# A change to a kernel

A Trainium2 kernel in raw Bass. Each change is traced through the code before it is run; then its result is given, and at the end why.

## The inputs

From the reference program:

~~~python
D_MODEL = 1024
BATCH = 1
SEQ = 512
DEPTH = 2
HEAD_DIM = 64
GRID_W = 64
MEM_LEN = 256
Q_BLOCK = 128
ROPE_THETA = 10000.0
EPS = 1e-6
NEG = -1e30
A_HEADS = 8
A_KV_HEADS = 2
B_HEADS = 8
B_KV_HEADS = 2
B_WINDOW = 128
C_HEADS = 8
C_Q_RANK = 256
C_KV_RANK = 128
C_NOPE = 64
C_ROPE = 32
C_V = 64
D_HEADS = 8
D_WIN_R = 8
D_WIN_C = 16
X_HEADS = 4
X_HEAD_DIM = 128
D_FF = -(-8 * D_MODEL // (3 * 256)) * 256
AB_SIZES = (A_HEADS * HEAD_DIM, A_KV_HEADS * HEAD_DIM, A_KV_HEADS * HEAD_DIM,
            B_HEADS * HEAD_DIM, B_KV_HEADS * HEAD_DIM, B_KV_HEADS * HEAD_DIM)
CD_SIZES = (C_Q_RANK, C_KV_RANK, C_ROPE,
            D_HEADS * HEAD_DIM, D_HEADS * HEAD_DIM, D_HEADS * HEAD_DIM)
IN_AB = sum(AB_SIZES)
IN_CD = sum(CD_SIZES)
MIX_AB = (A_HEADS + B_HEADS) * HEAD_DIM
MIX_CD = C_HEADS * C_V + D_HEADS * HEAD_DIM
DEPTH_2 = 1
N_BRANCH = 3
MIX_W = D_MODEL // 2
RWKV_HEAD = 64
RWKV_HEADS = MIX_W // RWKV_HEAD
RWKV_DECAY_RANK = 64
RWKV_A_RANK = 64
RWKV_G_RANK = 128
def setup_inputs(seed=0):
    out = dict(first_inputs(seed))
    for name, value in second_inputs(seed + 1).items():
        if name != "x":
            out[name + "_2"] = value
    return out
def setup_inputs(seed=0):
    import zlib
    import numpy as np
    out = dict(_drawn_inputs(seed))
    spreads = {}
    factors = {'g_mix': 2.736,
     'g_qa': 8.0,
     'g_ka': 8.0,
     'sink_b': 8.0,
     'g_cq': 8.0,
     'g_ckv': 5.859,
     'rpb_d': 4.681,
     'g_xq': 4.938,
     'g_mem': 3.441,
     'norm_mix_2': 3.113,
     'rw_w_up_2': 3.531,
     'rw_a0_2': 5.598,
     'rw_k_k_2': 64.0,
     'rw_k_a_2': 8.0,
     'rw_ln_w_2': 42.718,
     'rw_ln_b_2': 45.898,
     's5_a_re_2': 64.0,
     's5_a_im_2': 38.792,
     's5_b_re_2': 55.264,
     's5_b_im_2': 55.472,
     's5_c_re_2': 55.024,
     's5_c_im_2': 55.2,
     's5_log_step_2': 40.088,
     's5_b_glu_2': 64.0,
     'gla_norm_2': 7.718,
     'norm_mem_2': 8.0,
     'norm_xattn_2': 8.0,
     'norm_ffn_2': 17.846,
     'ffn_conv_b_2': 18.183,
     'norm_final_2': 7.995}
    for name, (base, spread) in spreads.items():
        noise = np.random.default_rng([zlib.crc32(name.encode()), seed]).standard_normal(out[name].shape)
        drawn = base * np.exp(spread * noise) if base else spread * noise
        out[name] = __import__('jax').numpy.asarray(drawn.astype(out[name].dtype))
    for name, factor in factors.items():
        out[name] = (out[name] * factor).astype(out[name].dtype)
    return out
~~~

## The kernel

This version passes the check below. Parts that the changes do not touch are left out, as marked.

~~~python
from contextlib import ExitStack
from dataclasses import dataclass
from typing import Any, Callable
import numpy as np
import concourse.bass as bass
from concourse import mybir
ALU = mybir.AluOpType
ACT = mybir.ActivationFunctionType
AX = mybir.AxisListType
F32 = mybir.dt.float32
P = 128
S = 512
# ... lines 13 to 19 left out
CH = 64
# ... lines 21 to 24 left out
UNIT_BLOCKS = 8
RING = 5
# ... lines 27 to 32 left out
def pack_columns(w, cols):
    w = np.concatenate([w, np.zeros((w.shape[0], 1), w.dtype)], axis=1)
    out = []
    for c in np.asarray(cols).reshape(-1, P):
        out.append(w[:, c].reshape(-1, P, P))
    return np.concatenate(out)
# ... lines 39 to 44 stand in the diff
        self.parts, self.blocks = [], 0
    def put(self, blocks):
        self.parts.append(blocks)
        self.blocks += len(blocks)
    def align(self, n):
        pad = -self.blocks % n
        if pad:
            self.put(np.zeros((pad, P, P), np.float32))
    def units(self):
# ... lines 54 to 57 left out
def seq(a, n):
    return np.arange(a, a + n)
def padded(index, width):
    out = np.full(width, -1)
    out[:len(index)] = index
    return out
def mla_tile(nope, rope):
    return np.concatenate([padded(nope, 64), padded(rope[:16], 32), padded(rope[16:], 32)])
# ... lines 66 to 77 left out
    for part in (b[:4, :k], b[:4, k:], b[4:]):
# ... lines 79 to 90 left out
def put_first_block(w, a):
    m = a['w_in_ab'][0]
    pairs = head_pairs(64, 4)
    w.put(pack_columns(m, np.concatenate([pairs, seq(512, 128), 768 + pairs, seq(1280, 128)])))
    w.align(2)
    w.put(pack_rows(m[:, np.concatenate([seq(640, 128), seq(1408, 128)])]))
    w.align(UNIT_BLOCKS)
    w.put(pack_down(a['w_out_ab'][0][np.concatenate([pairs, 512 + pairs])]))
    put_cross(w, a['w_xq'][0], a['w_xkv'][0], a['w_xo'][0])
    put_ffn(w, a['w_gate_up'][0], a['w_down'][0])
# ... lines 101 to 114 stand in the diff
    w.put(pack_down(a['w_out_cd'][0]))
    put_cross(w, a['w_xq'][1], a['w_xkv'][1], a['w_xo'][1])
# ... lines 117 to 129 left out
    up = np.concatenate([a['gla_gk_up_2'][0], np.zeros((16, 256), np.float32)])
# ... lines 131 to 153 left out
    for part in parts:
# ... lines 155 to 167 left out
    at, out = 0, {}
# ... lines 169 to 208 left out
    at, out = 0, {}
# ... lines 210 to 247 left out
class Signal:
    def __init__(self, sem):
        self.sem, self.total, self.base = sem, 0, 0
    def up(self, n=1):
        self.total += n
        return self.sem, n
    def at(self, n):
        return self.sem, self.base + n
    def now(self):
        return self.sem, self.total
SIGNALS = ['loaded', 'projected', 'freed', 'squared', 'summed', 'rooted', 'copied', 'normed', 'rotated',
# ... lines 259 to 266 left out
           'r_t', 'r_tok', 'r_tt', 'r_turned', 'r_u', 'r_u0', 'r_u0p', 'r_vb', 'r_w',
           'r_wp',
           'w_sum', 'w_p', 'w_p1', 'w_u', 'w_c', 'w_c11', 't_sum', 'd_x', 'd_freed', 's5_bt', 'conv_gate', 'conv_up',
# ... lines 270 to 272 left out
           'w_s2', 'w_s4', 'g_fin', 'x_sum', 'x_ln', 'x_root', 'prescaled', 'g_upd', 'g_st', 'g_y', 'g_add', 'g_sq', 'g_sum', 'g_ms', 'g_ln', 'g_root', 'g_gate']
SHARED = {'x_scaled': 'biasin0', 'x_kept': 'biasin1', 'x_back': 'biasin2', 'l_p': 'r_A', 'l_out': 'r_Bt', 'l_copy': 'r_G', 'c_sq': 'r_K', 'c_sum': 'r_O', 'c_ln': 'r_T', 'c_root': 'r_Tt',
# ... lines 275 to 281 stand in the diff
    while due:
        first = min(due, key=lambda d: (d[0], d[1]))
        first[0] = next(first[2], None)
        if first[0] is None:
            due.remove(first)
class S5Tables:
    LEVELS = 7
    def __init__(self, net):
        p = net.place
        self.net, self.s = net, net.s
        self.bb, self.tmp = p('s5_bbar', [P, 3, S], 82), p('s5_tmp', [P, 2, 1024], 88)
        self.er, self.ei = p('s5_er', [P, 16, P], 96), p('s5_ei', [P, 16, P], 104)
        self.bt, self.ca, self.direct = p('s5_bt', [P, 4, S], 112), p('s5_ca', [P, 3, S], 120), p('s5_direct', [P, 4, 32], 126)
        self.big = p('s5_big', [P, 4, S], 128)
        self.fac, self.small = p('s5_fac', [P, 5, 16], 140), p('s5_small', [P, 48], 140.375)
        self.init, self.end, self.turn = (p(n, [P, 2, 16], 140.625 + 0.125 * i) for i, n in enumerate(('s5_init', 's5_end', 's5_turn')))
        self.work, self.next = p('s5_work', [P, 12, 16], 81), p('s5_square', [P, 3, 16], 81.75)
    def loads(self, sync):
        for dst, src in ((self.small[:, :], self.net.s5_small_d), (self.big[:, :, :], self.net.s5_big_d)):
            sync.dma_start(dst, src).then_inc(*self.s['s5_loaded'].up(16))
    def act(self, act):
# ... lines 303 to 309 left out
        act.wait_ge(*s['copied'].at(1))
        act.activation(f[:, 0, :], t, ACT.Exp).then_inc(*s['act'].up())
        yield
        act.wait_ge(*s['copied'].at(2))
# ... lines 314 to 318 left out
        for _ in range(8):
            yield
        for j in range(5):
            act.wait_ge(*s['turned'].at(j + 1))
            out = self.bt[:, j, :] if j < 4 else self.direct[:, :, :].rearrange("p a b -> p (a b)")
            act.activation(out, self.net.ps[:, 5 - 4 * (j % 2), 0:S if j < 4 else P], ACT.Copy).then_inc(*s['s5_bt'].up())
# ... lines 325 to 333 left out
        s, ps = self.s, self.net.ps
# ... lines 335 to 342 left out
    def dve(self, dve):
        s, n = self.s, 16
        two_pi = 2.0 * np.pi
        hi = 6.28125
        mid = float(np.float32(two_pi - hi) // 2.0 ** -20 * 2.0 ** -20)
        lo = float(two_pi - hi - mid)
        magic = 12582912.0
        ar, ai, _ = (self.small[:, n * j:n * (j + 1)] for j in range(3))
# ... lines 351 to 355 left out
        tt = lambda o, a, b, op: step(dve.tensor_tensor(o, a, b, op))
        ts = lambda o, a, x, y, p, q: step(dve.tensor_scalar(o, a, x, y, p, q))
# ... lines 358 to 362 left out
        dve.tensor_tensor(t, dt, ar, ALU.mult).then_inc(*s['copied'].up())
# ... lines 364 to 369 left out
        dve.tensor_scalar(r, r, 3.1415925, -3.1415925, ALU.min, ALU.max).then_inc(*s['copied'].up())
# ... lines 371 to 393 left out
        part = lambda v: v.rearrange("p (g c) -> p g c", g=n)
# ... lines 395 to 405 left out
        sq = self.next
        dve.tensor_tensor(sq[:, 0, :], cos, cos, ALU.mult).then_inc(*s['vec'].up())
        dve.tensor_tensor(sq[:, 1, :], sin, sin, ALU.mult).then_inc(*s['vec'].up())
        dve.tensor_tensor(mag, mag, mag, ALU.mult).then_inc(*s['vec'].up())
        step(dve.tensor_tensor(sq[:, 2, :], cos, sin, ALU.mult))
        dve.tensor_tensor(pr, sq[:, 0, :], sq[:, 1, :], ALU.subtract).then_inc(*s['vec'].up())
# ... lines 412 to 427 left out
                dve.tensor_scalar(self.ca[:, 1, :], self.ca[:, 0, :], -1.0, None, ALU.mult).then_inc(*s['vec'].up())
            yield
        sq = self.next
# ... lines 431 to 436 left out
            dve.tensor_tensor(new_re, re, c, ALU.mult).then_inc(*s['vec'].up())
            step(dve.tensor_tensor(x, im, d, ALU.mult))
            dve.tensor_tensor(new_re, new_re, x, ALU.subtract).then_inc(*s['vec'].up())
            if k == 6:
                yield
            dve.tensor_tensor(new_im, re, d, ALU.mult).then_inc(*s['vec'].up())
            step(dve.tensor_tensor(y, im, c, ALU.mult))
            step(dve.tensor_tensor(new_im, new_im, y, ALU.add))
            dve.tensor_tensor(sq[:, 0, :], pr, pr, ALU.mult).then_inc(*s['vec'].up())
            dve.tensor_tensor(sq[:, 1, :], pi, pi, ALU.mult).then_inc(*s['vec'].up())
            step(dve.tensor_tensor(sq[:, 2, :], pr, pi, ALU.mult))
            dve.tensor_tensor(pr, sq[:, 0, :], sq[:, 1, :], ALU.subtract).then_inc(*s['vec'].up())
# ... lines 449 to 451 left out
class PairBuffers:
    def __init__(self, net):
        spots = [32, 34, 36, 38, 42, 44, 46, 48, 132, 134, 136]
        t = [net.place(f'pair{j}', [P, S], kb) for j, kb in enumerate(spots)]
        self.cum = self.T = t[0]
        self.dif = self.Tt = t[1]
        self.e1 = self.mt = t[2]
        self.e0 = self.A = t[3]
        self.ei = self.G = t[4]
        self.kk = self.Bt = t[5]
        self.sq = t[6]
        self.O = [t[6], t[10]]
        self.kp = self.K = t[7]
        self.u = self.mv = t[8]
        self.ms = self.lt = t[9]
        self.atok = net.place('pair_atok', [P, 4, P], 138)
# ... lines 468 to 470 left out
class Down:
    PAIRS = DT // 2
    def __init__(self, net, top, bottom, kb, gain=None, second=None, banks=None, heads=None, ready=None, ends=False):
        p, tag, half = net.place, net.names, top.shape[1]
        net.names += 1
        self.net, self.s, self.top, self.bottom, self.gain, self.second = net, net.s, top, bottom, gain, second
        self.banks, self.heads, self.ready = banks, heads, ready
        self.w_ahead, self.t_ahead = 1 if banks or heads or ready else 0, 1 if banks else 0
        self.filled, self.ends, self.x_ready = 0, ends, None
        self.chunks = [slice(k, min(k + 4, half)) for k in range(0, half, 4)]
        self.ts, self.sums = p(f'hid_sums{tag}', [P, 3, half, 256], kb[0]), p(f'd_sums{tag}', [P, 2, 4, S], kb[1])
        self.u, self.v = p(f'd_u2{tag}', [P, 256], kb[2]), p(f'd_u3{tag}', [P, 256], kb[2] + 1)
        self.xsq = p(f'd_xsq{tag}', [P, 2, S], kb[3])
        self.last_sums = p(f'd_last{tag}', [P, 4, S], kb[4]) if ends else None
        net.align(UNIT_BLOCKS)
        self.first = net.block_at // UNIT_BLOCKS
    def done(self, q, n):
        return (len(self.chunks) + 3) * q + len(self.chunks) - 1 + n
# ... lines 489 to 501 left out
        net, lo = self.net, slice(0, 256)
        if step == 1:
            net.await_units(pe, self.first, 0)
        top, _ = net.pair_units(self.first, 0)
# ... lines 506 to 515 left out
        net, s, ts, sums, first, n_chunks = self.net, self.s, self.ts, self.sums, self.first, len(self.chunks)
        top_x, bottom_x = self.top, self.bottom
        lo, hi = slice(0, 256), slice(256, 512)
# ... lines 519 to 568 left out
        net.block_at = (first + 2 * n_chunks * self.PAIRS) * UNIT_BLOCKS
        net.unit = first + 2 * n_chunks * self.PAIRS - 1
    LAST_AT = {1: (4, 0), 6: (4, 1), 7: (5, 0), 2: (6, 0), 4: (6, 1), 5: (1, 0), 3: (7, 0)}
    def last_region(self, name):
        bank, j = self.LAST_AT[name]
        return self.net.ps[:, bank, 256 * j:256 * j + 256]
    def last_pair_pe(self, pe, banks):
        net, s, ts, first, chunks = self.net, self.s, self.ts, self.first, self.chunks
        lo, hi, q, ones, ps = slice(0, 256), slice(256, 512), self.PAIRS - 1, net.c('ones'), net.ps
        base, ends = q * len(chunks), len(chunks) - 1
        block_of = lambda w, k: w[:, k * P:(k + 1) * P]
# ... lines 580 to 613 left out
    def last_pair_dve(self, dve, banks, gain, ms, w):
        net, s, u, v, done, q = self.net, self.s, self.u, self.v, self.done, self.PAIRS - 1
        lo, hi, m, at = slice(0, 256), slice(256, 512), 2 * self.PAIRS - 2, self.last_region
        def add(t, part, y, signal='vec'):
# ... lines 618 to 624 left out
            dve.tensor_scalar(ms[:, part], net.ps[:, banks[n], part], 1.0 / D, EPS, ALU.mult, ALU.add).then_inc(*s['vec'].up())
# ... lines 626 to 629 left out
        dve.tensor_copy(u[:, :], at(1)).then_inc(*s['vec'].up())
        add(m, lo, at(1))
        dve.wait_ge(*s['vec'].now())
        dve.tensor_tensor(u[:, :], u[:, :], at(6), ALU.add).then_inc(*s['vec'].up())
# ... lines 634 to 636 left out
        dve.tensor_tensor(v[:, :], u[:, :], at(7), ALU.add).then_inc(*s['vec'].up())
# ... lines 638 to 665 left out
        net = self.net
# ... lines 667 to 669 left out
        net, s, m = self.net, self.s, DT - 2
        lo, hi = slice(0, 256), slice(256, 512)
# ... lines 672 to 690 left out
    def weight_sums(self, dve, g):
        net, s, n_chunks = self.net, self.s, len(self.chunks)
        if 2 <= g < n_chunks * self.PAIRS - self.ends:
            q, c = divmod(g - 2, n_chunks)
            dve.wait_ge(*s['w_p'].at(self.done(q, 4) if c == n_chunks - 1 else self.done(q, 0) - (n_chunks - 2) + c))
        net.await_units(dve, self.first, g)
        top, bottom = net.pair_units(self.first, g)
        c = self.chunks[g % n_chunks]
        net.sum_weights(dve, top, bottom, self.sums_of(g), c.stop - c.start, s['w_sum'])
    def rhs_sums(self, dve, c):
        k, x, y, ts, lo, hi = self.chunks[c], self.top, self.bottom, self.ts, slice(0, 256), slice(256, 512)
        self.net.sum_rhs(dve, [x[:, k, lo], x[:, k, hi], y[:, k, lo], y[:, k, hi]],
                         [x[:, k, hi], ts[:, 0, k, :], ts[:, 1, k, :], ts[:, 2, k, :]], self.s['t_sum'])
    def dve(self, dve, between=None):
        net, s, n_chunks = self.net, self.s, len(self.chunks)
        u, v, xsq, region, done = self.u, self.v, self.xsq, self.region, self.done
        lo, hi = slice(0, 256), slice(256, 512)
# ... lines 708 to 718 left out
        def combine(q):
# ... lines 720 to 724 left out
            dve.wait_ge(*s['w_p'].at(done(q, 1)))
            dve.tensor_copy(u[:, :], region(q, 0)).then_inc(*s['vec'].up())
# ... lines 727 to 730 left out
            dve.tensor_tensor(u[:, :], u[:, :], region(q, 1), ALU.add).then_inc(*s['vec'].up())
            dve.wait_ge(*s['w_p'].at(done(q, 2)))
            dve.wait_ge(*s['vec'].now())
            dve.tensor_tensor(v[:, :], u[:, :], region(q, 2), ALU.add).then_inc(*s['vec'].up())
# ... lines 735 to 740 left out
            dve.wait_ge(*s['w_p'].at(done(q, 3)))
# ... lines 742 to 744 left out
            dve.wait_ge(*s['w_p'].at(done(q, 4)))
            xt = net.x[:, m, hi]
            dve.tensor_tensor(xt, xt, region(q, 6), ALU.add).then_inc(*s['d_freed'].up())
# ... lines 748 to 760 left out
                    dve.tensor_scalar(net.root[:, :], net.sumsq[:, :], self.second(0), None, ALU.mult).then_inc(*s['vec'].up())
# ... lines 762 to 771 left out
    def act(self, act, between=None):
        net, s = self.net, self.s
        for m in range(DT):
# ... lines 775 to 778 left out
            act.wait_ge(*s['d_freed'].at(m // 2 + 1))
# ... lines 780 to 782 left out
            act.activation(self.xsq[:, m % 2, :] if m else net.sumsq[:, :], net.x[:, m, :],
# ... lines 784 to 789 stand in the diff
        self.net, self.s, self.ps = net, net.s, net.ps
        self.ys, self.low, self.merged, self.sg, self.tmp, self.g = ys, low, merged, sg, tmp, g
        self.gate_rw, self.y_rw = gate_rw, y_rw
        self.s1, self.s2, self.s3 = (t[:, :] for t in sums)
        self.pairs, self.units = self.BOTH + self.GATES, []
        self.items = ([('pair', p) for p in range(self.BOTH)] + [('rest', 0)] + [('g', i) for i in range(4)]
                      + [('pair', p) for p in range(self.BOTH, self.pairs)] + [('last', i) for i in range(DT)])
    def gates_until(self, kind):
        return self.BOTH + 4 if kind == 'g' else self.pairs + 4
# ... lines 799 to 825 left out
    def branch_pe(self, pe, b, due):
        s, net = self.s, self.net
        side = net.contract_steps(pe, self.ps[:, 6, :], net.tiles(self.ys[b // DT]), s['f_branch'])
# ... lines 829 to 835 left out
    def pair_pe(self, pe, p, due):
        s, net = self.s, self.net
        steps, late, own = due
        both = p < self.BOTH
        yield steps[0]
        net.align(UNIT_BLOCKS)
        unit = net.block_at // UNIT_BLOCKS
        self.units.append(unit)
        t_of = lambda j, k: net.h_sums[:, j, k, :] if j else net.h[:, k, 256:512]
        side = net.two_steps(pe, p, unit, [self.s1, self.s2, self.s3, self.s2], t_of, (5, 7), 2 if late else 0)
# ... lines 846 to 863 left out
    def pe(self, pe):
        s, net = self.s, self.net
        for (kind, i), due in zip(self.items, self.due):
# ... lines 867 to 870 left out
            elif kind == 'g':
                yield due[0]
                if i == 0:
                    pe.wait_ge(*s['w_c11'].at(self.BOTH))
                if i < 2:
                    pe.wait_ge(*s['w_c'].at(2 * self.BOTH))
# ... lines 877 to 879 left out
            else:
                if i == 0:
                    self.last_unit = net.block_at // UNIT_BLOCKS
                side = net.contract_steps(pe, self.ps[:, self.last_bank(i), :], net.tiles(self.y_rw), s['f_branch'])
# ... lines 884 to 897 left out
    def act(self, act):
        s = self.s
        for (kind, i), due in zip(self.items, self.due):
            if kind == 'pair':
                steps, out = due[0], self.target(i)
# ... lines 903 to 929 left out
    def pair_sums(self, dve, p, part):
        s, net = self.s, self.net
        u = self.units[p]
        top, bottom = net.ring[:, u % RING, :], net.ring[:, (u + 1) % RING, :]
        a11, a12, a21, a22 = top[:, 0:512], top[:, 512:1024], bottom[:, 0:512], bottom[:, 512:1024]
# ... lines 935 to 939 left out
            dve.tensor_tensor(self.s1, a21, a22, ALU.add).then_inc(*s['vec'].up())
            self.s1_made = s['vec'].now()
            dve.tensor_tensor(self.s3, a11, a21, ALU.subtract).then_inc(*s['vec'].up())
# ... lines 943 to 946 left out
            dve.tensor_tensor(self.s2, self.s1, a11, ALU.subtract).then_inc(*s['w_s2'].up())
        else:
            dve.wait_ge(*s['w_s2'].at(p + 1))
            dve.tensor_tensor(self.s2, a12, self.s2, ALU.subtract).then_inc(*s['w_s4'].up())
    def dve(self, dve):
        s, ps, lo, hi = self.s, self.ps, slice(0, 256), slice(256, 512)
        yield 1
        for part in range(2):
# ... lines 955 to 965 left out
                dve.tensor_copy(a_hi, ps[:, 5, lo]).then_inc(*s['vec'].up())
                dve.wait_ge(*s['vec'].now())
                dve.tensor_tensor(a_hi, a_hi, ps[:, 5, hi], ALU.add).then_inc(*s['w_u'].up())
# ... lines 969 to 977 left out
                dve.tensor_tensor(b_hi, a_hi, ps[:, 7, lo], ALU.add).then_inc(*s['w_u'].up())
                dve.wait_ge(*s['w_u'].at(3 * i + 2))
                dve.tensor_tensor(b_hi, b_hi, ps[:, 7, hi], ALU.add).then_inc(*s['w_u'].up())
# ... lines 981 to 986 left out
                dve.tensor_tensor(b_lo, a_hi, ps[:, 7, lo], ALU.add).then_inc(*s['w_c'].up())
                dve.wait_ge(*s['w_c'].at(2 * i + 1))
                dve.tensor_tensor(a_hi, a_hi, ps[:, 7, hi], ALU.add).then_inc(*s['w_c'].up())
# ... lines 990 to 1006 left out
    def __init__(self, net, early, late):
        self.net, self.s, self.base = net, net.s, net.s['v_out'].total
        self.early, self.late = ([(net.s['v_p'].at(n), *c) for n, *c in copies] for copies in (early, late))
# ... lines 1010 to 1019 left out
    def done(self, late):
        return self.s['v_out'].sem, self.base + len(self.early) + (len(self.late) if late else 0)
# ... lines 1022 to 1039 left out
    def __init__(self, nc):
        self.nc = nc
# ... lines 1042 to 1055 left out
class Net:
# ... lines 1057 to 1092 left out
    def c(self, name):
        a, n = self.ccol[name]
        return self.cst[:, a:a + n]
# ... lines 1096 to 1110 left out
    def align(self, n):
        self.block_at = -(-self.block_at // n) * n
    def next_block(self, pe, n=1):
        u, j = divmod(self.block_at, UNIT_BLOCKS)
        if u != self.unit:
            pe.wait_ge(self.arrived[u % RING], 16 * (u // RING + 1))
            self.unit = u
        self.block_at += n
        return self.ring[:, u % RING, j * P:(j + n) * P]
    def release(self, mm):
        if self.s['used'].total < self.unit:
            mm.then_inc(*self.s['used'].up(self.unit - self.s['used'].total))
    unit = stage = 0 - 1
    def contract(self, pe, out, rhs, signal, deferred=False, ready='prepared'):
        for k, r in enumerate(rhs):
            if deferred:
                pe.wait_ge(*self.s[ready].at(k + 1))
            w = self.next_block(pe)
            mm = pe.matmul(out, w, r, start=(k == 0), stop=(k == len(rhs) - 1))
            if k == len(rhs) - 1:
                mm.then_inc(*signal.up())
            else:
                self.release(mm)
# ... lines 1134 to 1609 left out
    def sum_rhs(self, dve, b, t, signals):
        s = self.s
        b11, b12, b21, b22 = b
        t1, t2, t3, t4 = t
        for out, x, y in ((t1, b12, b11), (t2, b22, t1), (t4, b21, t2), (t3, t2, b11)):
            if out is not t1 and out is not t3:
                dve.wait_ge(*signals.now())
            dve.tensor_tensor(out, x, y, ALU.subtract).then_inc(*signals.up())
# ... lines 1618 to 1755 left out
    def combine_first(self, dve, i, p1, u, v, c22, bank=None):
        s, ps = self.s, self.ps
        b = pair_bank(i) if bank is None else bank
        dve.wait_ge(*s['w_p'].at(7 * i + (2 if i else 3)))
        dve.wait_ge(*s['w_p1'].at(i + 1))
        dve.tensor_tensor(u, p1, ps[:, b + 1, 0:256], ALU.add).then_inc(*s['w_u'].up())
        dve.wait_ge(*s['w_p'].at(7 * i + (3 if i else 4)))
        dve.wait_ge(*s['w_u'].at(3 * i + 1))
        dve.tensor_tensor(v, u, ps[:, b + 2, 0:256], ALU.add).then_inc(*s['w_u'].up())
        dve.wait_ge(*s['w_p'].at(7 * i + (4 if i else 5)))
        dve.wait_ge(*s['w_u'].at(3 * i + 2))
        dve.tensor_tensor(c22, v, ps[:, b + 3, 0:256], ALU.add).then_inc(*s['w_u'].up())
# ... lines 1768 to 1773 left out
    def combine_last(self, dve, i, u, c21, c12, bank=None):
        s, ps = self.s, self.ps
        b = pair_bank(i) if bank is None else bank
        dve.wait_ge(*s['w_p'].at(7 * i + 6))
        dve.tensor_tensor(c21, u, ps[:, b + 2, 0:256], ALU.add).then_inc(*s['w_c'].up())
        dve.wait_ge(*s['w_p'].at(7 * i + 7))
        dve.tensor_tensor(c12, u, ps[:, b + 3, 0:256], ALU.add).then_inc(*s['w_c'].up())
# ... lines 1781 to 1911 left out
    def tiles(self, buf, n=None, first=0):
        return [buf[:, i, :] for i in range(first, n or buf.shape[1])]
    def heads_opening(self, q, k, v, groups):
# ... lines 1915 to 1920 left out
        tiles = [(self.v('g_qa'), 0, q[:, i, :]) for i in range(4)] + [(self.v('g_ka'), 0, k[:, 0, :])]
        tiles += [(None, 2, q[:, 4 + i, :]) for i in range(4)] + [(None, 2, k[:, 1, :])]
        n, heads, opening = len(tiles), 5, 2
        hn = self.tiles(self.h)
        base = lambda m: nrm[:, m % 3, :] if m < heads else raw[:, m % 3, :]
# ... lines 1926 to 1935 left out
        with stage as block:
            @block.tensor
            def _(pe):
                def sums(m):
# ... lines 1940 to 1956 left out
                for e in range(DT):
# ... lines 1958 to 1963 left out
                    for t in range(4):
                        mm = pe.matmul(v_half(t), hn[e][:, t * P:(t + 1) * P], block_, start=(e == 0 and t % 2 == 0), stop=(e == DT - 1),
                                       skip_group_check=True)
# ... lines 1967 to 2013 left out
            def _(dve):
                def finish(m):
                    _, r, dst = tiles[m]
# ... lines 2017 to 2021 left out
                    dve.tensor_tensor(t1[:, :], base(m), rope[:, r, :], ALU.mult).then_inc(*s['vec'].up())
                    dve.tensor_tensor(t2[:, :], swapped[:, m % 3, :], rope[:, r + 1, :], ALU.mult).then_inc(*s['vec'].up())
                    dve.wait_ge(*s['vec'].now())
                    dve.tensor_tensor(dst, t1[:, :], t2[:, :], ALU.add).then_inc(*s['mixed'].up())
                def open_tile(m):
                    dve.wait_ge(*s['projected'].at(m + 1))
                    dve.tensor_tensor(raw[:, m % 3, :], ps[:, m % 2, :], self.root[:, :], ALU.mult).then_inc(*s['opened'].up())
                dve.wait_ge(*s['vec_in'].at(16))
# ... lines 2030 to 2050 left out
            def _(sync):
                sync.dma_start(self.x[:, 0, :], self.x_d[:, 0, :]).then_inc(*s['x_in0'].up(16))
                sync.dma_start(self.vec[:, :], self.vec_d).then_inc(*s['vec_in'].up(16))
# ... lines 2054 to 2058 left out
                sync.dma_start(self.cst[:, 0:first], self.const_d[:, 0:first]).then_inc(*s['const_in'].up(16))
                self.prefetch(sync, 2)
                for i in range(4):
                    sync.dma_start(rope[:, i, :], self.rope_d[i]).then_inc(*s['ropes_in'].up(16))
# ... lines 2063 to 2084 left out
    def mixer_cd(self, down):
        p = self.place
        q, k, v = p('q_c', [P, 8, S], 0), p('k_c', [P, 8, S], 48), p('v_c', [P, 4, S], 40)
        qd, kd, vd = p('q_d', [P, 4, S], 16), p('k_d', [P, 4, S], 24), p('v_d', [P, 4, S], 32)
# ... lines 2089 to 2101 left out
    def latent_inputs(self, down, q, k, v, qd, kd, vd, groups):
# ... lines 2103 to 2106 left out
        rope = p('rope_c', [P, 2, S], 132)
        ms, w, c_rs, c_ms = (p(n, [P, S], kb) for n, kb in (('l_mean', 72), ('l_w', 74), ('c_root', 76), ('c_mean', 78)))
# ... lines 2109 to 2115 stand in the diff
        evac = Evacuation(self, vd_out[:2], vd_out[2:])
        evac.turned = s['c_mix'].at(8)
        with stage as block:
            @block.tensor
            def _(pe):
                down.pe(pe)
                for i in range(5):
                    if i >= 2:
                        pe.wait_ge(*s['l_out'].at(i - 1))
                    if i != 3:
                        self.contract(pe, ps[:, i % 2, :], hg, s['l_p'], deferred=i == 0, ready='x_g')
                    else:
                        for _ in self.group_steps(pe, 1, hg, s['l_p']):
# ... lines 2129 to 2172 stand in the diff
                self.align(4)
                at = self.block_at
                for t in (0, 2):
                    self.block_at = at
                    if t:
                        scores()
                    for k, l in enumerate(hn):
                        w = self.next_block(pe, 4)
# ... lines 2181 to 2189 left out
            def _(act):
# ... lines 2191 to 2193 left out
                for i in range(3):
                    act.wait_ge(*s['l_out'].at(i + 1))
                    act.activation(sq[:, i, :], low[:, i, :], ACT.Square).then_inc(*s['c_sq'].up())
                for i, (bank, n, rs) in enumerate(((3, 2, c_rs), (4, 1, k_rs))):
                    act.wait_ge(*s['c_sum'].at(i + 1))
# ... lines 2199 to 2201 left out
                def copied(j):
                    act.wait_ge(*s['l_p'].at(j + 5))
                    act.activation(qk_dst[j], ps[:, j % 2, :], ACT.Copy).then_inc(*s['l_copy'].up())
                copied(1)
                act.wait_ge(*s['kr_sum'].at(1))
# ... lines 2207 to 2214 stand in the diff
                    act.wait_ge(*s['c_raw'].at(i + 1))
# ... lines 2216 to 2223 stand in the diff
                evac.act(act, evac.early)
            @block.vector
            def _(dve):
                down.dve(dve)
                self.root_dve(dve, 2, ms[:, :], w[:, :])
                def unnormed(i, dst):
                    dve.wait_ge(*s['l_p'].at(i + 1))
                    dve.tensor_tensor(dst, ps[:, i % 2, :], self.root[:, :], ALU.mult).then_inc(*s['l_out'].up())
                unnormed(0, low[:, 0, :])
# ... lines 2233 to 2240 stand in the diff
                    dve.tensor_scalar(mean[:, :], ps[:, bank, :], 1.0 / (n * P), EPS, ALU.mult, ALU.add).then_inc(*s['vec'].up())
                    dve.wait_ge(*s['c_root'].at(i + 1))
                    dve.wait_ge(*s['vec'].now())
                    self.refine(dve, rs[:, :], mean[:, :], w[:, :])
                    for j, t in enumerate(tiles):
                        dve.scalar_tensor_tensor(out=t, in0=t, scalar=self.v(gain, j), in1=rs[:, :], op0=ALU.mult,
                                                 op1=ALU.mult).then_inc(*s['c_norm'].up())
                turned = slice(64, P)
# ... lines 2249 to 2251 left out
                dve.wait_ge(*s['kr_rot'].at(1))
# ... lines 2253 to 2258 stand in the diff
                    dve.tensor_tensor(t1[turned, :], q[turned, i, :], rope[turned, 0, :], ALU.mult).then_inc(*s['vec'].up())
# ... lines 2260 to 2263 left out
                for i in range(8):
                    dve.wait_ge(*s['c_k'].at(i + 1))
                    if i == 0:
                        dve.wait_ge(*s['kr_done'].at(1))
# ... lines 2268 to 2274 stand in the diff
                for i in range(2):
# ... lines 2276 to 2305 left out
    def rwkv_gates(self, at):
# ... lines 2307 to 2319 left out
        def act_(act, low, sw, a):
# ... lines 2321 to 2325 left out
            for m in range(8):
# ... lines 2327 to 2331 left out
                act.activation(dst[:, i, :], ps[:, m % 5, :], ACT.Sigmoid, bias=self.v(bias, i)).then_inc(*s['r_ranked'].up())
        return pe_, act_
    def pair_pe(self, pe, i, at, rkv, b, tok, gap):
# ... lines 2335 to 2342 left out
        def turn(bank, src):
            for t in range(4):
                mm = pe.transpose(ps[:, bank, t * P:(t + 1) * P], src[:, t * P:(t + 1) * P], self.c('ident'))
            mm.then_inc(*s['r_turned'].up())
# ... lines 2347 to 2353 left out
        def turn_across(banks, src):
# ... lines 2355 to 2359 left out
            mm.then_inc(*s['r_turned'].up())
# ... lines 2361 to 3004 left out
    def unit_done(self, mm, u):
        if self.s['used'].total < u:
            mm.then_inc(*self.s['used'].up(u - self.s['used'].total))
# ... lines 3008 to 3428 left out
def kernel(**inputs):
# ... lines 3430 to 3433 left out
    dram = {n: nc.dram_tensor(n, a.shape, mybir.dt.from_np(a.dtype), kind="ExternalInput").ap() for n, a in arrays.items()}
    out_d = nc.dram_tensor("out_dram", (P, DT, S), F32, kind="ExternalOutput").ap()
# ... lines 3436 to 3439 left out
~~~

## The check

Each version is built for the chip and then run in the instruction-level simulator with its race detector on. The run must end, and the outputs must be finite and agree with the reference within bounds. A version can fail by a data race, a semaphore race, a deadlock, NaN or inf, wrong values, a read of memory that it has not written, or a refusal by the build. The simulator fills memory that was never written with NaN and refuses most reads of bytes that still belong to an earlier tile.

## Change 1, to the kernel above

~~~diff
--- before.py
+++ after.py
@@ -39,6 +39,9 @@
 def pack_rows(w):
     k, n = w.shape
     return w.reshape(k // P, P, n // P, P).transpose(0, 2, 1, 3).reshape(-1, P, P)
+LATENT_ORDER = ('heads', 0, 1), ('heads', 2, 3), ('keys', 0), ('heads', 4, 5), ('keys', 1), ('heads', 6, 7)
+HEAD_UNITS = 0, 1, 4, 7
+KEY_UNITS = 2, 5
 MIX_ORDER = (0, 1, 2, 3, 4, 5, 6, 7, 8, 9, 12, 13, 10, 11)
 class StreamWriter:
     def __init__(self):
@@ -101,14 +104,18 @@
     m = a['w_in_cd'][0]
     w.put(pack_columns(m, seq(0, 384)))
     w.put(pack_groups(m[:, 384:416]))
-    w.put(pack_columns(m, seq(416, 384)))
+    w.put(pack_columns(m, seq(416, 256)))
     w.put(pack_columns(np.concatenate([np.eye(32, dtype=np.float32)] * 4), mla_tile([], seq(0, 32))))
-    w.put(pack_columns(m, seq(800, 128)))
-    for h in range(8):
-        w.put(pack_columns(a['w_uq'][0], mla_tile(seq(96 * h, 64), seq(96 * h + 64, 32))))
-        w.put(pack_columns(a['w_ukv'][0], padded(seq(128 * h, 64), 128)))
-        w.put(pack_columns(m, seq(928 + 128 * (h // 2), 128))[4 * (h % 2):4 * (h % 2) + 4])
-    w.align(4)
+    w.align(UNIT_BLOCKS)
+    w.put(pack_columns(m, seq(672, 256)))
+    for part in LATENT_ORDER:
+        if part[0] == 'keys':
+            w.put(pack_columns(m, seq(928 + 256 * part[1], 256)))
+        else:
+            for h in part[1:]:
+                w.put(pack_columns(a['w_uq'][0], mla_tile(seq(96 * h, 64), seq(96 * h + 64, 32))))
+                w.put(pack_columns(a['w_ukv'][0], padded(seq(128 * h, 64), 128)))
+            w.align(UNIT_BLOCKS)
     w.put(pack_rows(a['w_ukv'][0][:, np.concatenate([seq(128 * h + 64, 64) for h in range(8)])]))
     w.put(pack_rows(m[:, 1440:1952]))
     w.align(UNIT_BLOCKS)
@@ -275,7 +282,7 @@
           'c_norm': 'r_cum', 'c_q': 'r_dif', 'c_raw': 'r_exp', 'c_rot': 'r_g', 'c_mix': 'r_kk', 'c_k': 'r_ln', 'c_kout': 'r_low',
           'c_v': 'r_masked', 'kr_rot': 'r_ms', 'kr_done': 'r_mv', 'kr_sum': 'r_wp', 'kr_raw': 'r_sum', 'rope_in': 'r_mvp',
           'm_acc': 'r_O', 'm_read': 'r_T', 'y_sum': 'r_r', 'y_ms': 'r_rank', 'y_ln': 'r_ranked', 'y_root': 'r_root', 's5_u': 'r_scored', 'used_gain': 'r_sq', 'x_in0': 'r_sum', 'x_in1': 'r_t', 'x_in2': 'r_tok', 'x_in3': 'r_tt', 'x_in4': 'r_wp',
-          'vec_in': 'r_turned', 'const_in': 'r_u', 'ropes_in': 'r_u0', 'opened': 'r_u0p', 'v_out': 'r_vb', 'c_v_out': 'r_w'}
+          'vec_in': 'r_turned', 'const_in': 'r_u', 'ropes_in': 'r_u0', 'opened': 'r_u0p', 'v_out': 'r_vb', 'c_v_out': 'r_w', 'p_sum': 'conv_up'}
 def weave(*programs):
     due = [[next(p, None), n, p] for n, p in enumerate(programs)]
     due = [d for d in due if d[0] is not None]
@@ -784,6 +791,109 @@
                            ACT.Square).then_inc(*s['resid_squared'].up())
             if self.gain:
                 act.activation(net.h[:, m, :], net.x[:, m, :], ACT.Copy, scale=self.gain(m)).then_inc(*s['x_g'].up())
+class TilePairs:
+    def __init__(self, net, tiles, ts, sums, u, v, p1, banks, dst):
+        self.net, self.s, self.ps = net, net.s, net.ps
+        self.tiles, self.ts, self.u, self.v, self.p1 = tiles, ts, u, v, p1
+        self.s1, self.s2, self.s3 = sums
+        self.banks, self.dst, self.units, self.made = banks, dst, {}, 0
+        self.lo, self.hi = slice(0, 256), slice(256, 512)
+    def begin(self):
+        self.made = self.s['w_p'].total - self.s['w_p'].base
+    def done(self, i, n):
+        return self.s['w_p'].at(self.made + 7 * i + n)
+    def steps(self, pe, i, unit, t_ready=None, marks=None):
+        s, net, ps, lo, hi = self.s, self.net, self.ps, self.lo, self.hi
+        self.units[i], released = unit, {0: unit} if marks is None else marks
+        top, bottom = net.ring[:, unit % RING, :], net.ring[:, (unit + 1) % RING, :]
+        block_of = lambda w, k: w[:, k * P:(k + 1) * P]
+        a, b = self.banks(i)
+        sk = lambda t: (lambda k: block_of(t, k))
+        tk = lambda j: (lambda k: self.ts[:, j, k, :])
+        products = ((a, lo, sk(top), lambda k: self.tiles[k][:, lo]), (a, hi, sk(self.s2), tk(1)),
+                    (b, lo, sk(self.s3), tk(2)), (b, hi, sk(self.s1), tk(0)),
+                    (a, lo, lambda k: block_of(top, 4 + k), lambda k: self.tiles[4 + k][:, lo]),
+                    (b, lo, lambda k: block_of(bottom, 4 + k), tk(3)),
+                    (b, hi, sk(self.s2), lambda k: self.tiles[4 + k][:, hi]))
+        for u in (unit, unit + 1):
+            pe.wait_ge(net.arrived[u % RING], 16 * (u // RING + 1))
+        for n, (bank, part, w, x) in enumerate(products):
+            if n == 0 and i:
+                pe.wait_ge(*s['w_c11'].at(i))
+            if n == 1:
+                pe.wait_ge(*s['w_s2'].at(i + 1))
+                if t_ready:
+                    pe.wait_ge(*t_ready)
+            if n == 2 and i:
+                pe.wait_ge(*s['w_c'].at(2 * i))
+            if n == 4:
+                pe.wait_ge(*s['w_u'].at(3 * i + 1))
+            if n == 5:
+                pe.wait_ge(*s['w_u'].at(3 * i + 3))
+            if n == 6:
+                pe.wait_ge(*s['w_s4'].at(i + 1))
+            for k in range(4):
+                mm = pe.matmul(ps[:, bank, part], w(k), x(k), start=n in (0, 2) and k == 0, stop=k == 3, skip_group_check=True)
+                if k == 3:
+                    mm.then_inc(*s['w_p'].up())
+                elif k == 0 and n in released:
+                    net.unit_done(mm, released[n])
+                elif n == 6 and k == 1:
+                    net.unit_done(mm, unit + 2)
+                if k == 3 and n == 6:
+                    net.block_at, net.unit = (unit + 2) * UNIT_BLOCKS, unit + 1
+                if k % 2:
+                    yield
+    def weight_sums(self, dve, i, part):
+        s, net, unit = self.s, self.net, self.units[i]
+        top, bottom = net.ring[:, unit % RING, :], net.ring[:, (unit + 1) % RING, :]
+        a11, a12, a21, a22 = top[:, 0:512], top[:, 512:1024], bottom[:, 0:512], bottom[:, 512:1024]
+        if part == 0:
+            for u in (unit, unit + 1):
+                dve.wait_ge(net.arrived[u % RING], 16 * (u // RING + 1))
+            if i:
+                dve.wait_ge(*self.done(i - 1, 4))
+                dve.wait_ge(*s['w_s4'].at(i))
+            dve.tensor_tensor(self.s1, a21, a22, ALU.add).then_inc(*s['vec'].up())
+            self.s1_made = s['vec'].now()
+            dve.tensor_tensor(self.s3, a11, a21, ALU.subtract).then_inc(*s['vec'].up())
+        elif part == 1:
+            if i:
+                dve.wait_ge(*self.done(i - 1, 7))
+            dve.wait_ge(*self.s1_made)
+            dve.tensor_tensor(self.s2, self.s1, a11, ALU.subtract).then_inc(*s['w_s2'].up())
+        else:
+            dve.wait_ge(*s['w_s2'].at(i + 1))
+            dve.wait_ge(*self.done(i, 2))
+            dve.tensor_tensor(self.s2, a12, self.s2, ALU.subtract).then_inc(*s['w_s4'].up())
+    def act_first(self, act, i):
+        act.wait_ge(*self.done(i, 1))
+        if i:
+            act.wait_ge(*self.s['w_u'].at(3 * i - 2))
+        act.activation(self.p1, self.ps[:, self.banks(i)[0], self.lo], ACT.Copy).then_inc(*self.s['w_p1'].up())
+    def act_last(self, act, i):
+        act.wait_ge(*self.done(i, 5))
+        act.activation(self.dst(i)[0], self.ps[:, self.banks(i)[0], self.lo], ACT.Copy).then_inc(*self.s['w_c11'].up())
+    def combine_first(self, dve, i):
+        s, ps, (a, b), lo, hi = self.s, self.ps, self.banks(i), self.lo, self.hi
+        dve.wait_ge(*s['w_p1'].at(i + 1))
+        dve.wait_ge(*self.done(i, 2))
+        if i:
+            dve.wait_ge(*s['w_c'].at(2 * i))
+        dve.tensor_tensor(self.u, self.p1, ps[:, a, hi], ALU.add).then_inc(*s['w_u'].up())
+    def combine_second(self, dve, i):
+        s, ps, b, lo, hi = self.s, self.ps, self.banks(i)[1], self.lo, self.hi
+        dve.wait_ge(*self.done(i, 4))
+        dve.wait_ge(*s['w_u'].at(3 * i + 1))
+        dve.tensor_tensor(self.v, self.u, ps[:, b, lo], ALU.add).then_inc(*s['w_u'].up())
+        dve.wait_ge(*s['w_u'].at(3 * i + 2))
+        dve.tensor_tensor(self.dst(i)[3], self.v, ps[:, b, hi], ALU.add).then_inc(*s['w_u'].up())
+    def combine_last(self, dve, i):
+        s, ps, b, lo, hi = self.s, self.ps, self.banks(i)[1], self.lo, self.hi
+        _, c12, c21, _ = self.dst(i)
+        dve.wait_ge(*self.done(i, 7))
+        dve.tensor_tensor(c21, self.u, ps[:, b, lo], ALU.add).then_inc(*s['w_c'].up())
+        dve.tensor_tensor(c12, self.u, ps[:, b, hi], ALU.add).then_inc(*s['w_c'].up())
 class MergeFill:
     BOTH, GATES = DT, DT // 2
     def __init__(self, net, ys, low, merged, sg, tmp, g, gate_rw, y_rw, sums):
@@ -2109,7 +2219,12 @@
         k_rs, k_ms, kraw = (p(n, [P, S], kb) for n, kb in (('k_root', 80), ('k_mean', 82), ('kr_raw', 84)))
         kparts = p('kr_parts', [P, S], 88)
         low_t, hg, hn = self.tiles(low), self.tiles(self.h), self.tiles(h)
-        qk_dst = self.tiles(qd) + self.tiles(kd)
+        qk_dst, lo, hi = self.tiles(qd) + self.tiles(kd), slice(0, 256), slice(256, 512)
+        ts = p('h_sums_c', [P, 4, 4, 256], 32)
+        u2, u3, p1 = (p(n, [P, 256], 90 + j)[:, :] for j, n in enumerate(('d_u2_c', 'd_u3_c', 'd_p1_c')))
+        sums = [p(n, [P, S], 136 + 2 * j)[:, :] for j, n in enumerate(('d_s1_c', 'd_s2_c', 'd_s3_c'))]
+        pairs = TilePairs(self, hn, ts, sums, u2, u3, p1, lambda i: (0, 1),
+                          lambda i: [t[:, part] for t in qk_dst[2 * i + 2:2 * i + 4] for part in (lo, hi)])
         kbank = lambda i: 7 if i % 2 else 2
         stage = self.phase()
         vd_out = [(t + 1, ('act', 'dve')[t % 2], vd[:, t, :], ps[:, 4 + t, :]) for t in range(4)]
@@ -2129,44 +2244,51 @@
                             pass
                     if i == 0:
                         self.root_pe(pe, 2)
-                for i in range(1, 4):
-                    pe.wait_ge(*(s['l_out'].at(i + 3) if i < 3 else s['l_copy'].at(1)))
-                    self.contract(pe, ps[:, i % 2, :], hn, s['l_p'], deferred=i == 1)
-                    if i == 1:
-                        pe.wait_ge(*s['d_freed'].at(4))
-                        for j in range(2):
-                            pe.wait_ge(*s['c_sq'].at(j + 1))
-                            mm = pe.matmul(ps[:, 3, :], self.c('ones'), sq[:, j, :], start=(j == 0), stop=(j == 1))
-                        mm.then_inc(*s['c_sum'].up())
-                        pe.wait_ge(*s['c_sq'].at(3))
-                        pe.matmul(ps[:, 4, :], self.c('ones'), sq[:, 2, :], start=True, stop=True).then_inc(*s['c_sum'].up())
-                    if i == 2:
-                        self.contract(pe, ps[:, 6, :], [kparts[:, :]], s['kr_sum'])
-                for i in range(8):
+                pe.wait_ge(*s['l_out'].at(4))
+                self.contract(pe, ps[:, 1, :], hn, s['l_p'], deferred=True)
+                pe.wait_ge(*s['d_freed'].at(4))
+                for j in range(2):
+                    pe.wait_ge(*s['c_sq'].at(j + 1))
+                    mm = pe.matmul(ps[:, 3, :], self.c('ones'), sq[:, j, :], start=(j == 0), stop=(j == 1))
+                mm.then_inc(*s['c_sum'].up())
+                pe.wait_ge(*s['c_sq'].at(3))
+                pe.matmul(ps[:, 4, :], self.c('ones'), sq[:, 2, :], start=True, stop=True).then_inc(*s['c_sum'].up())
+                self.contract(pe, ps[:, 6, :], [kparts[:, :]], s['kr_sum'])
+                self.align(UNIT_BLOCKS)
+                pairs.begin()
+                pe.wait_ge(*s['l_out'].at(5))
+                pe.wait_ge(*s['l_copy'].at(1))
+                for _ in pairs.steps(pe, 0, self.block_at // UNIT_BLOCKS, s['p_sum'].at(4)):
+                    pass
+                first = self.block_at // UNIT_BLOCKS
+                def head(i):
+                    self.block_at = (first + HEAD_UNITS[i // 2]) * UNIT_BLOCKS + 3 * (i % 2)
                     if i == 0:
                         pe.wait_ge(*s['c_norm'].at(3))
                     if i == 1:
                         pe.wait_ge(*s['kr_rot'].at(1))
                     if i >= 2:
                         pe.wait_ge(*s['c_raw'].at(i - 1))
-                    self.contract(pe, ps[:, 5 + i % 2, :], low_t[0:2], s['c_q'])
+                    for j in range(2):
+                        mm = pe.matmul(ps[:, 5 + i % 2, :], self.next_block(pe), low_t[j], start=(j == 0), stop=(j == 1))
+                    mm.then_inc(*s['c_q'].up())
                     if i >= 2:
                         pe.wait_ge(*s['c_kout'].at(i - 1))
-                    self.contract(pe, ps[:, kbank(i), :], low_t[2:3], s['c_k'])
-                    j = i // 2
-                    if i % 2 == 0:
-                        pe.wait_ge(*s['l_copy'].at(j + 2))
-                    for n in range(4):
-                        e = 4 * (i % 2) + n
-                        mm = pe.matmul(ps[:, j % 2, :], self.next_block(pe), hn[e], start=(e == 0), stop=(e == 7))
-                        if e == 7:
-                            mm.then_inc(*s['l_p'].up())
-                        else:
-                            self.release(mm)
+                    pe.matmul(ps[:, kbank(i), :], self.next_block(pe), low_t[2], start=True, stop=True).then_inc(*s['c_k'].up())
+                for j, (unit, counts, marks) in enumerate(((KEY_UNITS[0], (3, 3, 3, 5), {2: first + 1, 5: first + 2}),
+                                                           (KEY_UNITS[1], (4, 3, 4, 3), {3: first + 5}))):
+                    side = pairs.steps(pe, j + 1, first + unit, marks=marks)
+                    for i, count in enumerate(counts):
+                        head(4 * j + i)
+                        for _ in range(count):
+                            next(side)
+                    next(side, None)
+                self.block_at = (first + 8) * UNIT_BLOCKS
                 def scores():
                     pe.wait_ge(*s['c_v_out'].at(4))
                     self.open_scores(pe, groups, 2)
-                pe.wait_ge(*s['l_copy'].at(7))
+                pe.wait_ge(*s['w_c11'].at(3))
+                pe.wait_ge(*s['w_c'].at(6))
                 pe.wait_ge(*s['c_kout'].at(8))
                 self.contract_tokens(pe, [ps[:, b, :] for b in range(4)], [[low[:, 2, t * P:(t + 1) * P] for t in range(4)]], 4, s['c_v'])
                 pe.wait_ge(*s['c_raw'].at(8))
@@ -2207,8 +2329,8 @@
                 act.activation(kraw[:, :], ps[:, 6, :], ACT.Copy).then_inc(*s['kr_raw'].up())
                 act.wait_ge(*s['kr_raw'].at(1))
                 self.swap_halves(act, kraw[:, :], k_swapped[:, :], 64).then_inc(*s['kr_rot'].up())
-                copied(2)
-                copied(3)
+                pairs.act_first(act, 0)
+                pairs.act_last(act, 0)
                 for i in range(8):
                     act.wait_ge(*s['c_q'].at(i + 1))
                     act.activation(q[:, i, :], ps[:, 5 + i % 2, :], ACT.Copy).then_inc(*s['c_raw'].up())
@@ -2216,8 +2338,10 @@
                     if i >= 3:
                         act.wait_ge(*s['c_mix'].at(i - 2))
                     self.swap_halves(act, q[:, i, :], swapped[:, i % 3, :], 64).then_inc(*s['c_rot'].up())
-                    if i % 2:
-                        copied(4 + i // 2)
+                    if i in (1, 4):
+                        pairs.act_first(act, 1 + i // 4)
+                    if i in (3, 6):
+                        pairs.act_last(act, 1 + i // 4)
                 for t in range(4):
                     act.wait_ge(*s['c_v'].at(t + 1))
                     act.activation(v[:, t, :], ps[:, t, :], ACT.Copy).then_inc(*s['c_v_out'].up())
@@ -2233,8 +2357,13 @@
                 self.scale_tiles(dve, self.tiles(self.x), lambda i: self.v('g_mix', DT + i), hn, self.root[:, :])
                 unnormed(1, low[:, 1, :])
                 unnormed(2, low[:, 2, :])
+                dve.wait_ge(*s['prepared'].now())
+                self.sum_rhs(dve, [h[:, k:k + 4, part] for k in (0, 4) for part in (lo, hi)],
+                             [ts[:, j, :, :] for j in range(4)], s['p_sum'])
                 unnormed(3, kparts[:, :])
                 unnormed(4, qd[:, 0, :])
+                pairs.weight_sums(dve, 0, 0)
+                pairs.weight_sums(dve, 0, 1)
                 for i, (bank, n, rs, mean, tiles, gain) in enumerate(((3, 2, c_rs, c_ms, low_t[0:2], 'g_cq'),
                                                                       (4, 1, k_rs, k_ms, low_t[2:3], 'g_ckv'))):
                     dve.wait_ge(*s['c_ln'].at(i + 1))
@@ -2253,6 +2382,12 @@
                 dve.tensor_tensor(t2[turned, :], k_swapped[turned, :], rope[turned, 1, :], ALU.mult).then_inc(*s['vec'].up())
                 dve.wait_ge(*s['vec'].now())
                 dve.tensor_tensor(kr[turned, :], kr[turned, :], t2[turned, :], ALU.add).then_inc(*s['kr_done'].up())
+                pairs.combine_first(dve, 0)
+                pairs.weight_sums(dve, 0, 2)
+                pairs.combine_second(dve, 0)
+                pairs.weight_sums(dve, 1, 0)
+                pairs.combine_last(dve, 0)
+                pairs.weight_sums(dve, 1, 1)
                 def finish(i):
                     dve.wait_ge(*s['c_raw'].at(i + 1))
                     dve.wait_ge(*(s['c_mix'].at(i) if i else s['kr_done'].at(1)))
@@ -2268,7 +2403,17 @@
                     dve.tensor_tensor(k[:, i, :], ps[:, kbank(i), :], kr[:, :], ALU.add).then_inc(*s['c_kout'].up())
                     if i:
                         finish(i - 1)
+                    if i in (1, 4):
+                        pairs.combine_first(dve, 1 + i // 4)
+                        pairs.weight_sums(dve, 1 + i // 4, 2)
+                    if i in (2, 6):
+                        pairs.combine_second(dve, 1 + i // 4)
+                    if i == 3:
+                        pairs.weight_sums(dve, 2, 0)
+                        pairs.combine_last(dve, 1)
+                        pairs.weight_sums(dve, 2, 1)
                 finish(7)
+                pairs.combine_last(dve, 2)
                 evac.dve(dve, evac.early)
             @block.sync
             def _(sync):
~~~

### Trace

1. Hunks in order.
 - Constants: `LATENT_ORDER`, `HEAD_UNITS`, `KEY_UNITS`.
 - Weight stream: column tiles 672–927 and the keys become unit-aligned pairs. Two heads of 3 blocks share a unit of 8.
 - `SHARED`: new name `p_sum` on `conv_up`.
 - `TilePairs`: seven-product Winograd pairs in two banks, with `w_p`, `w_p1`, `w_u`, `w_c`, `w_c11`, `w_s2`, `w_s4`.
 - Allocation: `ts` at 32 KB (16 KB), `u2`, `u3`, `p1` at 90–93, sums at 136–142, banks (0, 1).
 - PE: one plain contract, pair 0, then pairs 1 and 2 woven with heads.
 - ACT: `copied(2..7)` becomes `act_first`/`act_last`.
 - DVE: `sum_rhs`, `weight_sums` and three combines are inserted.

2. Stream against reader. Tiles 416 and 544 are read by loop trip i=4 and the next contract. The eye block then feeds `kparts`, and `align` reaches unit F with columns 672–927. With first=F+2, the heads lie in first+0, +1, +4, +7 and the keys in +2,+3 and +5,+6. `HEAD_UNITS`, `KEY_UNITS` and `+ 3 * (i % 2)` match. The V weights start at first+8, and the 4-block reads there start at 0 or 4 mod 8.

3. Is the algebra right? `sum_rhs` gives t1=B12-B11, t2=B22-t1, t4=B21-t2, t3=t2-B11. The weights are S1=A21+A22, S2=S1-A11, S3=A11-A21, S4=A12-S2. Bank a lo holds P1 then C11, and a hi holds S2·t2. Bank b lo holds S3·t3 plus A22·t4, and b hi holds S1·t1 plus S4·B22. `c21 = u + b lo` and `c12 = u + b hi` follow, and `c22` is read before n=5. `dst(0)` is qd 2,3, `dst(1)` kd 0,1 and `dst(2)` kd 2,3. Values agree.

4. Accumulate flags: `start=n in (0, 2) and k == 0`. n=0 clears the bits of bank a, n=1 finds the hi bits clear and overwrites, and n=4 adds to lo. n=2 does the same for b. This fits the Trainium skill's PSUM page: `first_mm` clears a whole bank's bits, not its data.

5. Ring of 5: can a unit be freed early, or never? Pair 0 raises `used` to F at n=0 and F+2 at n=6; n=6 waits `w_s4`, so DVE's ring reads are over. Pair 1's 14 yields split 3,3,3,5. After head1 come n1's second half and n2, where mark 2 frees unit first. After head3, n5 frees first+1 and n6 frees +2,+3. Pair 2's split 4,3,4,3 reaches n3 after head5, freeing first+4. Each release follows its last reader. DVE's wait for first+3 in `weight_sums(1, 0)` needs F freed. PE reaches n6 because `w_u` 3 and `w_s4` 1 were posted earlier by DVE.

6. Can the three queues block? Pair 0: n1 needs `w_s2` 1, made before the norm roots, and n4 needs `w_u` 1, which needs `act_first(0)` after `kr_rot`. Both roots' sums and `kr_sum` precede the pair on PE. Pair 1: ACT issues `act_first(1)` after head 1, DVE combines at i=1 and combine_second is at i=2, before n5 which follows head 3. Pair 2: n5 falls after head6 and needs `w_u` 9, made at DVE i=6 after `c_k` 7, which head6 posts first. Closing waits are `w_c11` 3 and `w_c` 6. No cycle appears.

7. Removed waits: `l_copy` 2..5 and 7 guarded banks 0 and 1. Pair 0 waits `l_out` 5 and `l_copy` 1. Later n0 waits `w_c11.at(i)`, n2 waits `w_c.at(2*i)`, and V waits `w_c11` 3 and `w_c` 6. Bank reuse is covered between pairs.

8. SBUF. `ts` at 32–48 overlays vd and v. V copies wait `c_v`, posted after the last pair matmul on PE. s1 and s3 rewrites wait `done(i-1, 4)`, s2 waits `done(i-1, 7)`, the in-place S4 waits `done(i, 2)`, p1 waits `w_u` 3i-2 and u waits `w_c` 2i. Some other tenants of 90–93 and 136–142 stand in left-out lines.

9. Each operand is legal: one PSUM input per DVE operation, fp32 throughout, 256 columns per matmul.

10. Are accesses inside one pair kept apart by bank? n=0 and n=1 both write bank a: `(a, lo, ...)`, `(a, hi, ...)`. ACT's read of P1 is gated by `act.wait_ge(*self.done(i, 1))`, which is n=0 alone. PE's n=1 is gated by `w_s2` and, for pair 0, `p_sum`; neither depends on that read by ACT. So `ps[:, 0, 0:256]` may be read by ACT while PE writes `ps[:, 0, 256:512]`. For pair 1, n1's second half comes just after head1, and `act_first(1)` comes soon after head1's `c_q`; they can meet. The PSUM page says that two engines on one bank and quadrant at once collide even at disjoint columns, and reads return wrong data.

11. Does another line order them? `combine_first` waits `done(i, 2)`, but that is DVE after ACT's copy. n4 waits `w_u`, too late for n1. Nothing orders n1 against the copy. The other same-bank reads are held apart: `combine_second` waits `done(i, 4)` and n5 waits `w_u` 3i+3; `act_last` reads a while PE is in b; `combine_last` waits `done(i, 7)`.

12. Contrast inside the printed code: `MergeFill` reads bank 5 lo and then bank 5 hi with no product wait between, so P1 is read there only once its bank is quiet, as far as printed. `Net.combine_first` takes its later products from separate banks b+1, b+2 and b+3. Packing P1 and P6 into one bank while waiting only for product 1 is new here.

13. Weighing: data flow, ring accounting and progress close. The remaining fault is the unordered same-bank ACT read against PE's n=1 write. The columns are disjoint, so it counts only if banks are judged, as the check's data-race class suggests. The forecast is a PSUM bank conflict in pair 0 or pair 1.

Verdict before the run: it fails with a data race (chance of passing: 39 in 100).

### Result

The version failed with a data race.

~~~text
PsumBankConflict: PSUM bank conflict (core 0): Activation READ(ps) and the earlier PE WRITE(ps) both use PSUM bank 0, partitions 0-31, and nothing orders them: the earlier instruction is PE instruction #1734 and engine Activation is only synchronized with PE instructions through #1730.
Prior Instruction I-4850 :  PE Matmult out=[dt.float32@ps_set+256:[[4096, 128], [1, 256]]] in=[dt.float32@h_sums_c_4384_set+1792:[[4096, 128], [1, 256]], dt.float32@d_s2_c_4389_set+384:[[512, 128], [1, 128]]] start_tensor_calc=False stop_tensor_calc=True tile_size=(128, 128) tile_position=(0, 0)  update:S[w_p]++1
Current Instruction I-5107 : ACT Activation wait:S[w_p]>=202 out=[dt.float32@d_p1_c_4387_set:[[256, 128], [1, 256]]] in=[dt.float32@ps_set:[[4096, 128], [1, 256]], 0, 1, 0] func=ActivationFunctionType.Copy  update:S[w_p1]++1
~~~

## Trying a fix

Step 10 found this fault. The current instruction, I-5107, is `act_first(0)` with `w_p` at 202, `done(0, 1)`, synchronized through #1730. The prior one, #1734, is n=1 at k=3, writing bank 0's upper half. The copy has to wait for product 2.

~~~diff
--- before.py
+++ after.py
@@ -868,5 +868,5 @@
             dve.tensor_tensor(self.s2, a12, self.s2, ALU.subtract).then_inc(*s['w_s4'].up())
     def act_first(self, act, i):
-        act.wait_ge(*self.done(i, 1))
+        act.wait_ge(*self.done(i, 2))
         if i:
             act.wait_ge(*self.s['w_u'].at(3 * i - 2))
~~~

Product 2 ends PE's writes to bank a until n=4, which waits for `w_u` and so for the copy. All three pairs are covered. No deadlock is added: product 2 is posted after head 1 in pair 1 and after head 4 in pair 2, without needing the later copy. The remaining risk is an overlap in left-out allocations at 32, 90 or 136 KB, or a signal conflict on `conv_up`, that the first fault hid. Chance of passing: 77 in 100.

The patched version passed the check.

The pass confirms that the conflict is gone and that the added wait closes no deadlock; the patched version was not run on a chip. The forecast's risks in left-out allocations and on `conv_up` were guesses, and none showed. The patch cures the fault. It gives up only the overlap of the P1 copy with product 2, the one at n=1. `combine_first`'s own wait for `done(i, 2)` is now implied by `w_p1`.

## Why change 1 failed

The deciding rule is from the Trainium skill's PSUM page: two engines conflict by bank and quadrant, even at disjoint columns. Before the change, `copied(j)` waited `l_p` at `j + 5`, posted by the last matmul of a contraction that filled its bank.

A chip is at risk too: the page measures `PSUM_COLLISION` and wrong reads for a TensorE write beside a ScalarE read. On a chip: not run.

The trace in hindsight. Steps 10 and 11 decided it, and both hold: the copy was gated by `self.done(i, 1)` and nothing held product 2, the one at n=1, back for it.

Recounted: 14 yields per pair; 3+3+3+5 and 4+3+4+3 both make 14; `used` and `w_u` 9 in steps 5 and 6 agree with the code.

Step 10 tries pairs 0 and 1 only. Pair 2 had the same gap, since `act_first(act, 2)` also waited for only the first of its pair's seven products; the one changed line mends all three.

The message settles step 13's doubt whether banks rather than bytes are judged. Some of step 8's other tenants of 90–93 and 136–142 lie in left-out lines, as does whatever precedes the bank 5 reads in step 12; the patched version passed, which gives no sign of a fault there. `LAST_AT` in `Down` also puts products 1 and 6 in one bank, bank 4, and the wait before its `tensor_copy(u[:, :], at(1))` is left out, so the printed code does not bear out step 12's claim that the packing with its wait is new. The trace named no second fault, and none showed.

To carry over. When a change packs two matmul products into halves of one PSUM bank, check that every reader of one half waits for the other half's product, or that the later product waits for the reader.
